# A change to a kernel

A Trainium2 kernel in raw Bass. Each change is traced through the code before it is run; then its result is given, and at the end why.

## The inputs

From the reference program:

~~~python
D_MODEL = 1024
BATCH = 1
SEQ = 256
DEPTH = 2
GRID_W = 64
CTX_LEN = 256
D_FF = 2816
MIX_W = D_MODEL
A_W = MIX_W // 2
B_W = MIX_W - A_W
GMLP_GROUPS = 4
GMLP_CH = A_W // GMLP_GROUPS
GMLP_CHUNK = 128
HGRN_HEADS = 4
HGRN_K = B_W // HGRN_HEADS
HGRN_V = B_W // HGRN_HEADS
HGRN_CHUNK = 64
IN_W = 2 * A_W + 5 * B_W
N_MOD = 9
EPS = 1e-6
POS_THETA = 10000.0
_first_inputs = first_inputs
_narrow_inputs = first_inputs
HEAD_DIM = 128
BLOCK = 128
NEG_INF = -1e30
RET_HEADS = D_MODEL // 256
RET_DK = 128
RET_DV = 256
RET_CHUNK = 128
RET_THETA = 10000.0
SWA_HEADS = D_MODEL // HEAD_DIM
SWA_KV_HEADS = 2
WINDOW = 128
T5_BUCKETS = 32
T5_MAX_DIST = 128
AX_HEADS = D_MODEL // HEAD_DIM
AX_KV_HEADS = 2
AX_THETA = 10000.0
D_FF_2 = 4 * D_MODEL
N_EVEN = (DEPTH + 1) // 2
N_ODD = DEPTH // 2
RET_Q = RET_HEADS * RET_DK
RET_V = RET_HEADS * RET_DV
SWA_Q = SWA_HEADS * HEAD_DIM
SWA_KV = SWA_KV_HEADS * HEAD_DIM
EVEN_IN = 2 * RET_Q + 2 * RET_V + SWA_Q + 2 * SWA_KV
def setup_inputs(seed=0):
    out = dict(first_inputs(seed))
    for name, value in second_inputs(seed + 1).items():
        if name != "x":
            out[name + "_2"] = value
    return out
def setup_inputs(seed=0):
    import zlib
    import numpy as np
    out = dict(_drawn_inputs(seed))
    spreads = {}
    factors = {'norm_mix_2': 3.181,
     'ret_norm_2': 8.0,
     'swa_q_norm_2': 8.0,
     'swa_k_norm_2': 8.0,
     'swa_sink_2': 8.0,
     't5_table_2': 4.087,
     'ax_q_norm_2': 8.0,
     'ax_k_norm_2': 8.0,
     'norm_mlp_2': 3.478}
    for name, (base, spread) in spreads.items():
        noise = np.random.default_rng([zlib.crc32(name.encode()), seed]).standard_normal(out[name].shape)
        drawn = base * np.exp(spread * noise) if base else spread * noise
        out[name] = __import__('jax').numpy.asarray(drawn.astype(out[name].dtype))
    for name, factor in factors.items():
        out[name] = (out[name] * factor).astype(out[name].dtype)
    return out
~~~

## The kernel

This version passes the check below. Parts that the changes do not touch are left out, as marked.

~~~python
from contextlib import ExitStack
import numpy as np
import concourse.bass as bass
from concourse import mybir
from concourse.alu_op_type import AluOpType as ALU
F32 = mybir.dt.float32
F32R = mybir.dt.float32r
U8 = mybir.dt.uint8
ACT = mybir.ActivationFunctionType
AXX = mybir.AxisListType.X
P = 128
D = 1024
KB = D // P
NL = 256
# ... lines 15 to 18 left out
EPS = 1e-6
# ... lines 20 to 22 left out
ADA_START = 16
# ... lines 24 to 36 left out
def plan_slots():
    plan, slot, unit, ada = [], 0, 0, ADA_START
    def phase(kind, slots, units, rate=0, **more):
        nonlocal slot, unit, ada
        plan.append(dict(kind=kind, slot=slot, slots=slots, unit=unit, units=units, ada=ada, rate=rate, **more))
# ... lines 42 to 44 left out
    norm = 0
    def do_norm(**more):
        nonlocal norm
        plan.append(dict(kind="norm", index=norm, slot=slot, unit=unit, ada=ada, **more))
        norm += 1
    def ffn(l, which, rate, tokens):
        do_norm(gain=("g_ffn1", "g_ffn2")[which], layer=l, mods=(0 + 6 * which, 1 + 6 * which), tokens=tokens,
                first=(l == 0 and which == 0))
        for t, nb in enumerate(THIRDS):
# ... lines 54 to 59 stand in the diff
    for l in range(2):
        both, lat = 512, (512 if l == 0 else 256)
        ffn(l, 0, 1, both)
        do_norm(gain="g_mix", layer=l, mods=(3, 4), tokens=both, first=False)
        phase("w_in", 14, 14, 1, tokens=lat, layer=l)
        plan.append(dict(kind="mixer", layer=l, unit=unit))
        plan.append(dict(kind="gate", layer=l, mod=5, half=False, ada=ada))
# ... lines 67 to 70 left out
        plan.append(dict(kind="late_norm", gain=gain, layer=l, final=final))
    for l in range(2):
        do_late_norm("g_mix2", l, final=(l == 0))
        phase("in_even" if l == 0 else "in_odd", 18 if l == 0 else 6, 18 if l == 0 else 6, tokens=256, layer=l)
        plan.append(dict(kind="even" if l == 0 else "odd", slot=slot, unit=unit))
        phase("down", 8 if l == 0 else 4, 4, tokens=256, kin=8, gate=None, layer=l, per=2 if l == 0 else 1, first=True)
        do_late_norm("g_mlp2", l)
        for h in range(2):
            phase("mlp_up", 8, 8, tokens=256, layer=l)
            phase("down", 8, 4, tokens=256, kin=8, gate=None, layer=l, per=2, first=(h == 0))
    for this, after in zip(plan, plan[1:] + [dict(kind=None)]):
# ... lines 82 to 87 stand in the diff
PLAN, SLOTS = plan_slots()
END_UNIT = PLAN[-1]["unit"] + PLAN[-1]["units"]
def shape_constants():
    j = np.arange(P)[:, None]
# ... lines 92 to 102 left out
    sums = np.concatenate(mf + mb + [j > t, j < t] + mask, axis=1).astype(np.float32)
    quarter = D // 4
    freq = (np.float32(10000.0) ** (-np.arange(quarter, dtype=np.float32) / np.float32(quarter))).astype(np.float32)
    tok = np.arange(NL)
# ... lines 107 to 145 left out
        self.eng, self.n, self.squares = eng, {}, 0
    def at(self, sem):
        return self.n.get(id(sem), 0)
    def skip(self, sem, by=1):
        self.n[id(sem)] = self.at(sem) + by
    def take(self, sem, by=1):
        self.skip(sem, by)
        self.eng.wait_ge(sem, self.at(sem))
def build(nc, T):
    ctx = ExitStack()
    with ctx:
# ... lines 157 to 169 left out
        def sem(name):
            return ctx.enter_context(nc.semaphore(name))
        X = place("X", [P, KB, 512])
        aH, aG, aZ, aT = room(32768), room(32768), room(57344), room(8192)
        HH = place("HH", [P, KB, 512], F32R, aH)
        HL = place("HL", [P, KB, 512], F32R, aH + 16384)
        GH = place("GH", [P, KB, 512], F32R, aG)
        GL = place("GL", [P, KB, 512], F32R, aG + 16384)
        aRaw = room(16384)
        RAW = place("RAW", [P, 2, KB, 256], F32, aRaw)
        WH = place("WH", [P, 2, KB, 256], F32R)
        WL = place("WL", [P, 2, KB, 256], F32R)
        ADA = place("ADA", [P, KB, 256])
        RSTD = place("RSTD", [P, 512])
        S2 = place("S2", [P, 2, 512], F32, aT)
        T2 = place("T2", [P, 2, 512], F32, aT + 4096)
# ... lines 186 to 191 left out
        SMALL = place("SMALL", [P, 4, P], F32, aSmall)
        ident, ones, rot_ret, rot_ax = (SMALL[:, i, :] for i in range(4))
        PR = place("PR", [P, PRM_N])
        SC = place("SC", [P, KB, 32], F32, aSmall + 1024)
        MODS = place("MODS", [P, 9, KB, 2])
# ... lines 197 to 200 left out
        DEC = place("DEC", [P, 3, 2, 4])
        SINK = place("SINK", [P, 8, 2])
        SINK8 = place("SINK8", [P, 8])
        LG = place("LG", [P, 3, 8])
        SM = place("SM", [P, 5, 16])
        QS = place("QS", [P, 16])
# ... lines 207 to 213 left out
        HOT = place("HOT", [33, 512], F32, aZ + 13312)
        T5 = place("T5", [33, 8], F32, aZ + 15360)
        BREL = place("BREL", [8, 512], F32, aZ + 15424)
# ... lines 217 to 221 left out
        U, Q, OG = Zfm[:, 0], Zfm[:, 1], Zfm[:, 2]
# ... lines 223 to 228 left out
        E = place("E", [P, 2, 2, 2, 4, P], F32, aH + 16384)
# ... lines 230 to 237 left out
        STATE = [place("ST0", [P, 4, 4, P], F32, aH), place("ST1", [P, 4, 4, P], F32, aH + 8192)]
        QHAT = [STATE[0][:, 2], STATE[1][:, 3]]
        Z2 = place("Z2", [P, 36, NL], F32, aZ)
        VA = Z2[:, 8:16, :].rearrange("p (b c) t -> p b (c t)", b=2)
        DK = place("DK", [P, 4, 512], F32, aZ + 36864)
        TB = place("TB", [P, HEADS, 384], F32, aZ + 36864 + 8192)
        RP = place("RP", [P, 4, 512], F32, aH)
        RY = place("RY", [P, KB, NL], F32, aH + 8192)
        ROT8 = place("ROT8", [P, KB, NL], F32, aH + 16384)
        RRS = place("RRS", [P, 4, NL], F32, aH + 16384)
        SB_ = place("SBS", [P, HEADS, 2, NL], F32, aH)
        PT = place("PT", [P, HEADS, 512], F32, aH + 16384)
        ROT10 = place("ROT10", [P, 10, NL], F32, aH)
        TAB = place("TAB", [P, 2048], F32, aM)
        G2H = GH[:, :, :].rearrange("p a (b t) -> p (a b) t", b=2)
        G2L = GL[:, :, :].rearrange("p a (b t) -> p (a b) t", b=2)
        PSA = ctx.enter_context(nc.psum_tensor("PSA", [P, 8, 512], F32))
        MODP = PSA[:, 7, 0:2 * ADA_HELD]
        ADAR = PSA[:, 7, 256:512]
        def bank(i):
            return PSA[:, i, :]
        scratch = nc.dram_tensor("scratch_bias", (HEADS, P * 513), F32, kind="Internal")
# ... lines 260 to 266 stand in the diff
        par_landed, sums_landed, x_landed = sem("par_landed"), sem("sums_landed"), sem("x_landed")
        hot_landed = sem("hot_landed")
        cond_ready = sem("cond_ready")
        t5_ready, brel_mm, brel_ready = sem("t5_ready"), sem("brel_mm"), sem("brel_ready")
        bias_stored, bias_landed = sem("bias_stored"), sem("bias_landed")
        x_ready = sem("x_ready")
        sq_ready, sq_used = sem("sq_ready"), sem("sq_used")
        var_ready, std_ready = sem("var_ready"), sem("std_ready")
        t_ready, hh_ready, h_ready = sem("t_ready"), sem("hh_ready"), sem("h_ready")
        gh_ready, gl_ready = sem("gh_ready"), sem("gl_ready")
# ... lines 277 to 295 left out
        block = ctx.enter_context(nc.Block())
        LO_CREDIT, BANK_CREDIT, GL_CREDIT = 2, 2, 2
        def repeat(eng, n, body, loop=True, first=0):
            if loop and n > first + 1:
                with eng.Fori(first, n) as i:
                    body(i)
            else:
                for i in range(first, n):
                    body(i)
        def streams(tokens):
            return [(0, slice(0, NL))] + ([(1, slice(NL, 2 * NL))] if tokens == 512 else [])
# ... lines 307 to 312 left out
        def has_ada(ph, it):
            return bool(ph["rate"]) and not (ph["kind"] == "w_in" and ph["ada"] + 2 * it + 1 >= ADA_UNITS)
# ... lines 315 to 368 left out
            def bounds(ph):
                sp.wait_ge(bounds_stored, 16)
                sp.wait_ge(mm_done, ph["slot"])
                rows = bounds_rows.ap().rearrange("(q n) x -> q (n x)", q=3)
                for q in range(2):
                    sp.dma_start(LBT[:, q], rows[q].partition_broadcast(P).rearrange("p (d x) -> p d x", d=2))\
                        .then_inc(lb_landed, 16)
                sp.dma_start(LBK[:], rows[2].partition_broadcast(P).rearrange("p (d x) -> p d x", d=2)).then_inc(lb_landed, 16)
# ... lines 377 to 384 left out
                    def body(it, ph=ph, first=False):
                        for j in range(2):
                            slot = it * 2 + (ph["slot"] + j)
                            if behind_mixer(ph) and it == 1 and j == 0:
                                sp.wait_ge(osum_ready, 4 if ph["layer"] == 0 else 6)
                            if not first:
                                sp.wait_ge(lo_ready[0], slot + 1)
                                sp.wait_ge(lo_ready[1], slot + 1)
                                weight_load(slot, j)
                            if ph["kind"] == "in_even" and it == 2 and j == 0:
                                tables(ph)
                            if ph["kind"] == "w_in" and ph["layer"] == 1 and it == 1 and j == 0:
                                bounds(ph)
                        if has_ada(ph, it):
                            ada_load(ada_group(ph, it))
# ... lines 400 to 410 left out
        def _(pe):
            n = Tally(pe)
            def three(out, a_hi, a_lo, b_hi, b_lo, start, stop):
                pe.matmul(out, a_hi, b_hi, start=start, stop=False)
                pe.matmul(out, a_hi, b_lo, start=False, stop=False)
                return pe.matmul(out, a_lo, b_hi, start=False, stop=stop)
            def slot_half(slot, kb):
                if kb % 4 == 0:
                    pe.wait_ge(lo_ready[kb // 4], slot + (LO_CREDIT + 1))
# ... lines 420 to 429 left out
            def ada_turn(ph, it):
                pe.wait_ge(mods_read, n.at(mods_read))
                pe.wait_ge(ada_landed, it * 16 + 16 * (ph["ada"] // 2 - 6))
                ada_rows(ADAR, ADA)
            def ada_finish(ph, it):
                pe.wait_ge(rows_copied, it + (ph["ada"] // 2 + 1))
                ada_columns(it * 4 + 2 * (ph["ada"] % ADA_HELD), 0)
# ... lines 437 to 460 left out
            def column_sums(out, start=True, stop=True, N=512):
                n.take(sq_ready)
                buf = S2[:, n.squares % 2, 0:N]
                n.squares += 1
# ... lines 465 to 471 stand in the diff
                    column_sums(bank(4)[:, 0:N], kb == 0, kb == KB - 1, N)
                if ph.get("mods"):
                    if ph["first"]:
# ... lines 475 to 478 left out
                    n.skip(mods_read)
            def unit_sums(ph, u):
                for kb in (2 * u, 2 * u + 1):
# ... lines 482 to 487 stand in the diff
                for tb in range(2):
                    mm = pe.matmul(bank(5)[:, 2 * tb:2 * tb + 2], RSTD[0:1, P * tb:P * tb + P], ones[0:1, 0:2],
                                   start=True, stop=True)
                mm.then_inc(rcol_mm, 1)
            def weights_phase(ph, normed, before):
                kind, N = ph["kind"], ph["tokens"]
                hbase = n.at(h_ready)
                loop = kind not in ("w_in", "in_even", "in_odd")
                def h_block(kb):
                    pe.wait_ge(h_ready, hbase + kb + 1)
# ... lines 498 to 500 left out
                def g_block(kb):
                    if kb % g_step == 0:
                        pe.wait_ge(gl_ready, gbase + kb // g_step + 1)
                def body(it, begins=False):
                    for j in range(2):
                        slot = it * 2 + (ph["slot"] + j)
                        pe.wait_ge(bank_read[j], it * 2 + (ph["unit"] + BANK_CREDIT))
# ... lines 508 to 512 left out
                        elif kind == "down":
                            g_hi, g_lo = (G2H, G2L) if ph["gate"] is None else (GH, GL)
                            mm = fm_slot(slot, j, j, N, lambda kb: g_hi[:, kb, 0:N], lambda kb: g_lo[:, kb, 0:N],
                                         nk=ph["kin"], each=g_block if j == 0 else None,
                                         k0=4 if behind_mixer(ph) and not 2 * it + j > 1 else 0)
                        else:
# ... lines 519 to 525 stand in the diff
                            factor_columns()
                        if has_ada(ph, it):
# ... lines 528 to 533 stand in the diff
                        for j in range(2):
                            mm = fm_slot(it * 4 + (ph["slot"] + 2 * v + j), v, j, NL, lambda kb: G2H[:, 8 * j + kb, :],
                                         lambda kb: G2L[:, 8 * j + kb, :], start=(j == 0), stop=(j == 1),
                                         each=(lambda kb: g_block(8 * j + kb)) if v == 0 else None)
                            mm.then_inc(mm_done, 1)
                        if ph["feeds"] and 2 * it + v:
                            unit_sums(ph, 2 * it + v - 1)
                if kind == "down" and ph["per"] == 2:
                    repeat(pe, ph["slots"] // 4, body_of_two_slot_units, ph is not PLAN[-1] and not ph["feeds"])
# ... lines 543 to 548 stand in the diff
                    n.skip(gl_ready, ph["blocks"])
                if kind == "mlp_up":
                    n.skip(gl_ready, 16)
            def read_out(ph):
                for p in range(2):
                    pe.wait_ge(bank_read[p], ph["unit"] + BANK_CREDIT)
# ... lines 555 to 567 left out
            def mixer(ph):
# ... lines 569 to 782 left out
            for i, ph in enumerate(PLAN):
# ... lines 784 to 791 left out
                    attention(ph)
                elif kind == "odd":
                    read_out(ph)
                    attention(ph)
# ... lines 796 to 812 stand in the diff
            def link(ins):
                ins.then_inc(act_chain, 1)
                n.take(act_chain)
            def split_hi(landings, j):
# ... lines 817 to 820 left out
            def after_slot(ph, it, s, body_slots):
                slot0 = ph["slot"] + s
                act.wait_ge(mm_done, it * body_slots + (slot0 + 1))
                if ph is PLAN[-1] and slot0 + body_slots * it + 2 >= SLOTS:
                    return
                split_hi(it * (8 * body_slots) + 16 * ((slot0 + 2) // 2 + 1), slot0 % 2)
            def square(dst_n, src, scale=1.0):
                if n.squares >= 2:
                    act.wait_ge(sq_used, n.squares - 1)
                act.activation(S2[:, n.squares % 2, 0:dst_n], src, ACT.Square, scale=scale).then_inc(sq_ready, 1)
                n.squares += 1
# ... lines 832 to 839 stand in the diff
                        square(N, X[:, kb, 0:N])
                n.take(var_ready)
                act.activation(RSTD[:, 0:N], RSTD[:, 0:N], ACT.Sqrt).then_inc(std_ready, 1)
                if ph["first"]:
                    split_hi(16, 0)
                    split_hi(16, 1)
                for kb in range(KB):
                    n.take(t_ready)
                    for s, t in streams(N):
                        ins = act.activation(HH[:, kb, t], T2[:, kb % 2, t], ACT.Identity,
                                             bias=MODS[:, ph["mods"][0], kb, s:s + 1])
                    ins.then_inc(hh_ready, 1)
            def ffn_up(ph):
                N = ph["tokens"]
                u0 = ph["unit"] + BANK_CREDIT
                def body(it):
                    after_slot(ph, it, 0, 2)
                    act.wait_ge(bank_read[1], it * 2 + u0)
                    for m in range(2):
                        act.activation(S2[:, m, 0:N], bank(m)[:, 0:N], ACT.Silu).then_inc(bank_read[0], 1)
                    after_slot(ph, it, 1, 2)
                    for m in range(2):
                        act.wait_ge(bank_read[1], it * 2 + (u0 + m + 1))
                        act.activation(blk(GH, it * 2 + m, slice(0, N)), T2[:, m, 0:N], ACT.Copy).then_inc(gh_ready, 1)
# ... lines 864 to 868 left out
            def mlp_up(ph):
                before = n.at(dve_to_act)
                def body(it, begins=False):
                    for j in range(2):
                        after_slot(ph, it, j, 2)
                        if begins and j == 0:
                            late_root(ph["late"])
                        c = slice(256 * j, 256 * j + 256)
                        for m in range(2):
                            act.wait_ge(dve_to_act, it * 4 + (before + 1 + 2 * j + m))
                            act.activation(blk(G2H, it * 4 + (2 * j + m), slice(0, NL)), S2[:, m, c], ACT.Square)\
                                .then_inc(gh_ready, 1)
# ... lines 881 to 884 left out
            def feeding_down(ph):
                N, per, late = ph["tokens"], ph["per"], ph["feeds"]
                for u in range(4):
# ... lines 888 to 890 left out
                    for m in range(2):
                        kb = 2 * u + m
                        act.wait_ge(bank_read[v], 2 * it + ph["unit"] + BANK_CREDIT + m + 1)
                        act.activation(HH[:, kb, 0:N], X[:, kb, 0:N], ACT.Copy, scale=late_gain(late, kb)).then_inc(hh_ready, 1)
# ... lines 895 to 901 left out
            def down(ph):
# ... lines 903 to 905 left out
                def body(it):
                    for s in range(2 * ph["per"]):
                        after_slot(ph, it, s, 2 * ph["per"])
                        if ph["squares"] and s % ph["per"] == ph["per"] - 1:
                            v = s // ph["per"]
                            act.wait_ge(bank_read[v], it * 2 + (ph["unit"] + 2 + BANK_CREDIT))
                            for m in range(2):
# ... lines 913 to 918 stand in the diff
            def w_in(ph):
                N, l = ph["tokens"], ph["layer"]
                if l == 0:
                    act.wait_ge(bias_stored, 16)
                    act.wait_ge(bounds_stored, 16)
                for i in range(14):
                    if i < 13:
                        after_slot(ph, i // 2, i % 2, 2)
                    else:
                        act.wait_ge(mm_done, ph["slot"] + 14)
                    j, which = i % 2, i // 2
                    for m in range(2):
                        b = bank(2 * j + m)
                        if which < 4:
                            per = token_major(ph, i) // 2
                            out = Ztm[:, (which + 1) % 4, per * m:per * m + per, 256 * j:256 * j + 256]
                            ins = act.activation(out, b[:, 0:256 * per].rearrange("p (a f) -> p a f", a=per),
                                                 ACT.Gelu_apprx_tanh if which == 3 else ACT.Copy)
                        else:
                            dst, f = {4: (U, ACT.Gelu_apprx_tanh), 5: (Q, ACT.Silu), 6: (OG, ACT.Silu)}[which]
                            ins = act.activation(dst[:, 2 * j + m, 0:N], b[:, 0:N], f)
                        ins.then_inc(bank_read[j], 1)
                    prepare(ph, i)
            def in_proj(ph):
# ... lines 943 to 1062 left out
            def attention(ph):
# ... lines 1064 to 1076 left out
                for half in range(2):
# ... lines 1078 to 1081 left out
                    for i in range(8 * half, 8 * half + 8):
                        h, b = i // 2, i % 2
                        if even:
                            ins = act.activation(SB_[:, h, b, :], SB_[:, h, b, :], ACT.Exp, bias=SM[:, 1, i:i + 1],
                                                 accum_out=SM[:, 3, i:i + 1])
                        else:
                            ins = act.activation(SB_[:, h, b, :], bank(h)[:, NL * b:NL * b + NL], ACT.Exp,
                                                 scale=QS[:, i:i + 1], bias=SM[:, 1, i:i + 1],
                                                 accum_out=SM[:, 3, i:i + 1])
                    ins.then_inc(act_to_dve, 1)
# ... lines 1092 to 1098 left out
            def setup(ph):
# ... lines 1100 to 1102 left out
                n.take(dve_to_act)
                act.activation(LBC[:, 3:5, :], LBC[:, 3:5, :], ACT.Exp).then_inc(act_to_dve, 1)
                n.take(dve_to_act)
                act.activation(LBC[:, 0:2, :], LBC[:, 0:2, :], ACT.Ln).then_inc(act_to_dve, 1)
# ... lines 1107 to 1119 stand in the diff
                elif ph["kind"] in ("even", "odd"):
                    read_out(ph)
                    if ph["kind"] == "even":
                        retention(ph)
# ... lines 1124 to 1137 left out
        def _(dve):
            n = Tally(dve)
            def link(ins):
                ins.then_inc(dve_chain, 1)
                n.take(dve_chain)
# ... lines 1143 to 1146 left out
            def after_slot(ph, it, s, body_slots):
                slot0 = ph["slot"] + s
                if ph is PLAN[-1] and slot0 + body_slots * it + 2 >= SLOTS:
                    return
                split_lo(it * body_slots + (slot0 + 2), slot0 % 2)
            def rows_copy(ph, it):
                if has_ada(ph, it):
                    g = ada_group(ph, it)
                    dve.wait_ge(ada_used, g + 1)
                    dve.tensor_copy(ROWS[:, 0, :], ADAR).then_inc(rows_copied, 1)
# ... lines 1157 to 1163 left out
            def gate(ph):
# ... lines 1165 to 1171 left out
            def inverse_rms(src, dst, width, signal, ready):
                dve.tensor_scalar(dst, src, 1.0 / width, EPS, ALU.mult, ALU.add).then_inc(signal, 1)
                n.take(ready)
                link(dve.reciprocal(dst, dst))
            def norm(ph):
                N, l = ph["tokens"], ph.get("layer", 0)
                mods = ph.get("mods")
                def modulations():
                    dve.wait_ge(ada_done, ph["ada"] // 2)
                    v, b = modulation(l, mods[0])
                    dve.tensor_tensor(MODS[:, mods[0]], v, b, ALU.add)
                    v, b = modulation(l, mods[1])
                    dve.tensor_tensor(MT[:], v, b, ALU.add).then_inc(mods_read, 1)
# ... lines 1185 to 1190 stand in the diff
                inverse_rms(bank(4)[:, 0:N], RSTD[:, 0:N], D, var_ready, std_ready)
                if ph["first"]:
                    for g in range(8):
# ... lines 1194 to 1200 left out
                hbase = n.at(h_ready)
                dve.wait_ge(gl_ready, n.at(gl_ready))
                if hbase:
                    dve.wait_ge(h_ready, hbase)
                def scaled(kb):
                    if kb >= 2:
                        dve.wait_ge(h_ready, hbase + kb - 1)
                    for s, t in streams(N):
                        a = MODS[:, mods[1], kb, s:s + 1]
                        ins = dve.scalar_tensor_tensor(T2[:, kb % 2, t], X[:, kb, t], a, RSTD[:, t], ALU.mult, ALU.mult)
                    ins.then_inc(t_ready, 1)
                def lower(kb):
                    n.take(hh_ready)
                    for s, t in streams(N):
                        ins = dve.scalar_tensor_tensor(HL[:, kb, t], T2[:, kb % 2, t], MODS[:, mods[0], kb, s:s + 1],
                                                       HH[:, kb, t].bitcast(F32), ALU.add, ALU.subtract)
                    ins.then_inc(h_ready, 1)
                scaled(0)
                for kb in range(KB):
                    if kb + 1 < KB:
                        scaled(kb + 1)
                    lower(kb)
# ... lines 1223 to 1228 stand in the diff
                log_lb, log_rest, kept, p0, p1 = (quads[:, i] for i in range(5))
                link(dve.tensor_tensor(kept, lb[:, :, 0], lb[:, :, 1], ALU.max))
                dve.tensor_tensor(p0, lb[:, :, 0], kept, ALU.subtract)
                dve.tensor_tensor(p1, lb[:, :, 1], kept, ALU.subtract).then_inc(dve_to_act, 1)
# ... lines 1233 to 1243 left out
                link(dve.tensor_scalar(p0, kept, 0.0, NEG, ALU.is_le, ALU.mult))
                n.take(act_to_dve)
                dve.tensor_tensor(log_lb, log_lb, p1, ALU.add)
# ... lines 1247 to 1256 stand in the diff
                def body(it):
                    after_slot(ph, it, 0, 2)
                    rows_copy(ph, it)
                    after_slot(ph, it, 1, 2)
                    dve.wait_ge(gl_ready, it * 2 + l0)
                    dve.wait_ge(mm_done, it * 2 + (ph["slot"] + 2))
                    for m in range(2):
                        dve.wait_ge(bank_read[0], it * 2 + (u0 + m + 1))
                        dve.tensor_tensor(T2[:, m, 0:N], S2[:, m, 0:N], bank(2 + m)[:, 0:N], ALU.mult)\
                            .then_inc(bank_read[1], 1)
                    for m in range(2):
                        dve.wait_ge(gh_ready, it * 2 + (g0 + m + 1))
                        rest(blk(GL, it * 2 + m, slice(0, N)), T2[:, m, 0:N], blk(GH, it * 2 + m, slice(0, N)))\
                            .then_inc(gl_ready, 1)
# ... lines 1271 to 1273 left out
            def late_mean(ph):
                n.take(sq_used, 2 * KB if ph["final"] else KB)
                r = RSTD[:, 0:NL]
                if ph["final"]:
# ... lines 1278 to 1280 left out
                    dve.scalar_tensor_tensor(r, r1, EPS, r, ALU.mult, ALU.add).then_inc(var_ready, 1)
                else:
                    dve.tensor_scalar(r, bank(4)[:, 0:NL], 1.0 / D, EPS, ALU.mult, ALU.add).then_inc(var_ready, 1)
# ... lines 1284 to 1288 left out
            def mlp_up(ph):
# ... lines 1290 to 1293 left out
                def body(it, begins=False):
# ... lines 1295 to 1317 left out
            def feeding_down(ph):
                N, per, late = ph["tokens"], ph["per"], ph["feeds"]
                for u in range(4):
# ... lines 1321 to 1324 left out
                    for m in range(2):
                        kb = 2 * u + m
                        x, b = X[:, kb, 0:N], bank(2 * v + m)[:, 0:N]
                        if ph["gate"] is None:
                            ins = dve.tensor_tensor(x, b, x, ALU.add)
                        else:
                            ins = dve.scalar_tensor_tensor(x, b, MODS[:, ph["gate"], kb, 0:1], x, ALU.mult, ALU.add)
                        ins.then_inc(bank_read[v], 1)
                    for m in range(2):
                        kb = 2 * u + m
                        n.take(hh_ready)
                        dve.scalar_tensor_tensor(HL[:, kb, 0:N], X[:, kb, 0:N], late_gain(late, kb), HH[:, kb, 0:N].bitcast(F32),
                                                 ALU.mult, ALU.subtract).then_inc(h_ready, 1)
                    after_slot(ph, it, per * v + per - 1, 2 * per)
                n.skip(h_ready, KB)
            def down(ph):
# ... lines 1341 to 1343 left out
                def body(it):
                    for v in range(2):
                        for s in range(per):
                            after_slot(ph, it, per * v + s, 2 * per)
                        if v == 0:
                            rows_copy(ph, it)
                        dve.wait_ge(mm_done, it * (2 * per) + (ph["slot"] + per * v + per))
                        for m in range(2):
                            for s, t in streams(N):
                                x = blk(X, it * 4 + (2 * v + m), t)
                                if ph["gate"] is None:
                                    ins = dve.tensor_tensor(x, bank(2 * v + m)[:, t], x, ALU.add)
                                else:
                                    a = MODS[:, ph["gate"], bass.ds(it * 4 + (2 * v + m), 1), s:s + 1]\
# ... lines 1358 to 1363 stand in the diff
                    if i < 13:
                        after_slot(ph, i // 2, i % 2, 2)
                    if i % 2 == 0:
                        rows_copy(ph, i // 2)
                    prepare(ph, i)
            def in_proj(ph):
                late = ph["late"]
                late_mean(late)
                for i in range(ph["slots"]):
# ... lines 1373 to 1376 left out
                    if not token_major(ph, i):
                        dve.wait_ge(mm_done, ph["slot"] + i + 1)
                        for m in range(2):
                            dve.tensor_tensor(Z2[:, 2 * i + m, :], bank(2 * j + m)[:, 0:NL], RSTD[:, 0:NL], ALU.mult)\
                                .then_inc(bank_read[j], 1)
# ... lines 1382 to 1571 left out
                def lower(h):
                    n.take(gh_ready)
                    rest(GL[:, 4 + h, 0:N], T2[:, h % 2, 0:N], GH[:, 4 + h, 0:N]).then_inc(gl_ready, 1)
                    n.skip(gl_ready)
# ... lines 1576 to 1625 left out
            def attention(ph):
# ... lines 1627 to 1652 left out
                for half in range(2):
                    n.take(pe_to_dve)
                    c = slice(8 * half, 8 * half + 8)
                    if even:
                        for i in range(8 * half, 8 * half + 8):
                            h, b = i // 2, i % 2
                            ins = dve.scalar_tensor_tensor(SB_[:, h, b, :], bank(h)[:, NL * b:NL * b + NL], QS[:, i:i + 1],
# ... lines 1660 to 1677 left out
                for i in range(4):
                    n.take(gh_ready)
                    rest(G2L[:, g0 + 2 * i:g0 + 2 * i + 2, :], bank(4 + i).rearrange("p (a t) -> p a t", a=2),
                         G2H[:, g0 + 2 * i:g0 + 2 * i + 2, :]).then_inc(gl_ready, 1)
# ... lines 1682 to 1684 left out
            dve.engine_nop().then_inc(bank_read[0], BANK_CREDIT)
            dve.engine_nop().then_inc(bank_read[1], BANK_CREDIT)
            dve.engine_nop().then_inc(gl_ready, GL_CREDIT)
# ... lines 1688 to 1692 left out
            x4 = X[:, :, 0:NL].rearrange("p k (r c) -> p k r c", c=64)
            dve.tensor_tensor(x4[:, 0:4], x4[:, 0:4], POS[:, 0:16].rearrange("p (k r) -> p k r", k=4).unsqueeze(3)
                              .to_broadcast([P, 4, 4, 64]), ALU.add)
            dve.tensor_tensor(x4[:, 4:8], x4[:, 4:8], POS[:, 16:272].rearrange("p (k c) -> p k c", k=4).unsqueeze(2)
# ... lines 1697 to 1703 stand in the diff
                elif ph["kind"] in ("even", "odd"):
                    read_out(ph)
                    if ph["kind"] == "even":
                        retention(ph)
                    attention(ph)
def kernel(**inputs):
# ... lines 1710 to 1712 left out
    def slots(w, cols, k0=0, k1=None):
        w = w[k0:k1]
        out = []
        for c in cols:
            s = np.zeros((P, KB, 256), np.float32)
            part = w[:, c:c + 256]
# ... lines 1719 to 1782 left out
~~~

## The check

Each version is built for the chip and then run in the instruction-level simulator with its race detector on. The run must end, and the outputs must be finite and agree with the reference within bounds. A version can fail by a data race, a semaphore race, a deadlock, NaN or inf, wrong values, a read of memory that it has not written, or a refusal by the build. The simulator fills memory that was never written with NaN and refuses most reads of bytes that still belong to an earlier tile.

## Change 1, to the kernel above

~~~diff
--- before.py
+++ after.py
@@ -54,6 +54,8 @@
             if l + which == 0 and t:
                 plan.append(dict(kind=("", "setup_loads", "setup")[t]))
             phase("ffn_up", nb, nb, rate, tokens=tokens, blocks=nb, layer=l, third=t)
+            if l + which == 0 and t == 2:
+                plan.append(dict(kind="bounds"))
             if t == 0:
                 plan.append(dict(kind="gate", layer=l, mod=2 + 6 * which, half=True, ada=ada))
             phase("down", 4, 4, rate, tokens=tokens, kin=nb, gate=2 + 6 * which, layer=l, per=1, first=(t == 0))
@@ -82,6 +84,12 @@
         this["squares"] = this["kind"] == "down" and after["kind"] == "norm"
         this["feeds"] = after if this["kind"] == "down" and after["kind"] == "late_norm" else None
         after["fed_by"] = this
+    for this in plan:
+        if this["kind"] == "norm":
+            this["by_stream"] = this["tokens"] == 512 and not this["first"]
+    for this, after in zip(plan, plan[1:] + [dict(kind=None)]):
+        this["ends_by_stream"] = after.get("by_stream", False)
+        after["begins_by_stream"] = this.get("by_stream", False)
     for before, this in zip(plan, plan[1:]):
         this["late"] = before if before["kind"] == "late_norm" else None
     return plan, slot
@@ -260,7 +268,7 @@
         bounds_rows = nc.dram_tensor("scratch_bounds", (24, P), F32, kind="Internal")
         w_landed = [sem("w_landed0"), sem("w_landed1")]
         hi_ready, lo_ready = sem("hi_ready"), [sem("lo_ready0"), sem("lo_ready1")]
-        mm_done = sem("mm_done")
+        mm_done, part_done = sem("mm_done"), sem("part_done")
         bank_read = [sem("bank_read0"), sem("bank_read1")]
         ada_landed, zada_landed = sem("ada_landed"), [sem(f"zada_landed{i}") for i in range(7)]
         ada_used, rows_copied, ada_done = sem("ada_used"), sem("rows_copied"), sem("ada_done")
@@ -465,7 +473,7 @@
                 pe.matmul(out, ones, buf, start=start, stop=stop).then_inc(sq_used, 1)
             def norm(ph):
                 N = ph["tokens"]
-                early = 0 if ph["first"] else 6
+                early = 0 if ph["first"] else KB if ph["by_stream"] else 6
                 if ph["first"]:
                     first_rows(0)
                 for kb in range(early, KB):
@@ -482,6 +490,43 @@
                     column_sums(bank(4)[:, 0:ph["tokens"]], kb == 0, bool(ph["feeds"]) and kb == KB - 1, ph["tokens"])
                     if ph["feeds"] and ph["feeds"]["final"]:
                         column_sums(bank(6)[:, 0:ph["tokens"]], kb == 0, kb == KB - 1, ph["tokens"])
+            def stream_sums(u):
+                for kb in (2 * u, 2 * u + 1):
+                    n.take(sq_ready)
+                    buf = S2[:, n.squares % 2, :]
+                    n.squares += 1
+                    for s, t in streams(512):
+                        mm = pe.matmul(bank(5 - s)[:, 0:NL], ones, buf[:, t], start=(kb == 0), stop=False)
+                    mm.then_inc(sq_used, 1)
+            def part_sums(u, s):
+                for kb in (2 * u, 2 * u + 1):
+                    column_sums(bank(5 - s)[:, 0:NL], False, kb == KB - 1, NL)
+            def units_by_stream(ph):
+                kin = ph["kin"]
+                def part(u, s):
+                    j, t = u % 2, streams(512)[s][1]
+                    for m in range(2):
+                        w = slice(P * m, P * m + P)
+                        for kb in range(kin):
+                            if s == 1 and m == 0:
+                                slot_half(ph["slot"] + u, kb)
+                            mm = three(bank(2 * (1 - s) + j)[:, NL * m:NL * m + NL], WH[:, j, kb, w], WL[:, j, kb, w],
+                                       GH[:, kb, t], GL[:, kb, t], kb == 0, kb == kin - 1)
+                    return mm
+                pe.wait_ge(bank_read[0], 2 + ph["unit"] + BANK_CREDIT)
+                part(2, 1).then_inc(part_done, 1)
+                stream_sums(1)
+                if has_ada(ph, 1):
+                    ada_turn(ph, 1)
+                part(3, 1).then_inc(part_done, 1)
+                part_sums(2, 1)
+                if has_ada(ph, 1):
+                    ada_finish(ph, 1)
+                pe.wait_ge(bank_read[1], 2 + ph["unit"] + BANK_CREDIT)
+                part(2, 0).then_inc(mm_done, 1)
+                part_sums(3, 1)
+                part(3, 0).then_inc(mm_done, 1)
+                part_sums(2, 0)
             def factor_columns():
                 pe.wait_ge(r_ready, n.at(r_ready) + 1)
                 n.skip(r_ready)
@@ -519,7 +564,10 @@
                             mm = fm_slot(slot, j, j, N, lambda kb: HH[:, kb, 0:N], lambda kb: HL[:, kb, 0:N], each=each)
                         mm.then_inc(mm_done, 1)
                         if (ph["squares"] or ph["feeds"]) and 2 * it + j:
-                            unit_sums(ph, 2 * it + j - 1)
+                            if ph["ends_by_stream"]:
+                                stream_sums(0)
+                            else:
+                                unit_sums(ph, 2 * it + j - 1)
                         if begins and j == 0:
                             unit_sums(ph["late"]["fed_by"], 3)
                         if ph["late"] and not loop and 2 * it + j == 2:
@@ -528,6 +576,39 @@
                             (ada_finish if j else ada_turn)(ph, it)
                         if kind == "w_in":
                             spatial_gate(ph, jj)
+                def pair_by_stream():
+                    def half(j, s):
+                        slot, t = ph["slot"] + j, streams(512)[s][1]
+                        def block(kb):
+                            if s == 1:
+                                slot_half(slot, kb)
+                            if j == 0:
+                                pe.wait_ge(h_ready, hbase + KB * (1 - s) + kb + 1)
+                        if kind == "w_in":
+                            for r in range(2):
+                                for kb in range(KB):
+                                    if r == 0:
+                                        block(kb)
+                                    tok = slice(P * (2 * s + r), P * (2 * s + r) + P)
+                                    mm = three(bank(2 * j + s)[:, 256 * r:256 * r + 256], HH[:, kb, tok], HL[:, kb, tok],
+                                               WH[:, j, kb, :], WL[:, j, kb, :], kb == 0, kb == KB - 1)
+                            return mm
+                        for kb in range(KB):
+                            block(kb)
+                            for m in range(2):
+                                w = slice(P * m, P * m + P)
+                                mm = three(bank(2 * j + m)[:, t], WH[:, j, kb, w], WL[:, j, kb, w], HH[:, kb, t], HL[:, kb, t],
+                                           kb == 0, kb == KB - 1)
+                        return mm
+                    for j in range(2):
+                        pe.wait_ge(bank_read[j], ph["unit"] + BANK_CREDIT)
+                        half(j, 1)
+                        if j == 0:
+                            part_sums(3, 0)
+                    for j in range(2):
+                        half(j, 0).then_inc(mm_done, 1)
+                        if has_ada(ph, 0):
+                            (ada_finish if j else ada_turn)(ph, 0)
                 def body_of_two_slot_units(it):
                     for v in range(2):
                         pe.wait_ge(bank_read[v], it * 2 + (ph["unit"] + BANK_CREDIT))
@@ -543,6 +624,12 @@
                 elif ph["late"]:
                     body(0, True)
                     repeat(pe, ph["slots"] // 2, body, loop, first=1)
+                elif ph["begins_by_stream"]:
+                    pair_by_stream()
+                    repeat(pe, ph["slots"] // 2, body, loop, first=1)
+                elif ph["ends_by_stream"]:
+                    body(0)
+                    units_by_stream(ph)
                 else:
                     repeat(pe, ph["slots"] // 2, body, loop and not ph["squares"] and not ph["feeds"] and not behind_mixer(ph))
                 if kind == "ffn_up":
@@ -796,17 +883,18 @@
                 elif kind in ("setup_loads", "late_norm"):
                     pass
                 elif kind == "setup":
+                    pe.wait_ge(hot_landed, 32)
+                    pe.matmul(bank(4)[0:8, :], T5[:], HOT[:], start=True, stop=True).then_inc(brel_mm, 1)
+                elif kind == "bounds":
                     pe.wait_ge(lbc_ready, 1)
                     pe.transpose(bank(5)[0:24, 0:P], LBC[:, 0:3, :].rearrange("p q x -> p (q x)"), ident).then_inc(lbr_mm, 1)
-                    pe.wait_ge(hot_landed, 32)
-                    pe.matmul(bank(4)[0:8, :], T5[:], HOT[:], start=True, stop=True).then_inc(brel_mm, 1)
                 elif kind == "gate":
                     n.skip(mods_read)
                 else:
                     normed = PLAN[i - 1]["kind"] in ("norm", "late_norm")
                     weights_phase(ph, normed, PLAN[i - 2 if PLAN[i - 1]["kind"] == "gate" else i - 1]["kind"])
                     if normed:
-                        n.skip(h_ready, KB)
+                        n.skip(h_ready, 2 * KB if PLAN[i - 1].get("by_stream") else KB)
         @block.scalar
         def _(act):
             n = Tally(act)
@@ -832,8 +920,38 @@
             def read_out(ph):
                 for p in range(2):
                     act.wait_ge(bank_read[p], ph["unit"] + BANK_CREDIT)
+            def norm_by_stream(ph):
+                down = ph["fed_by"]
+                def squares(u, s):
+                    t = streams(512)[s][1]
+                    act.wait_ge(bank_read[1 - s], down["unit"] + BANK_CREDIT + 2 + u - 1)
+                    for m in range(2):
+                        square(NL, X[:, 2 * u + m, t])
+                def root(s):
+                    r = RSTD[:, streams(512)[s][1]]
+                    n.take(var_ready)
+                    act.activation(r, r, ACT.Sqrt).then_inc(std_ready, 1)
+                def high(s, kbs):
+                    t = streams(512)[s][1]
+                    for kb in kbs:
+                        n.take(t_ready)
+                        act.activation(HH[:, kb, t], T2[:, kb % 2, t], ACT.Identity,
+                                       bias=MODS[:, ph["mods"][0], kb, s:s + 1]).then_inc(hh_ready, 1)
+                squares(2, 1)
+                squares(3, 1)
+                after_slot(down, 1, 0, 2)
+                root(1)
+                squares(2, 0)
+                after_slot(down, 1, 1, 2)
+                high(1, range(0, 4))
+                squares(3, 0)
+                high(1, range(4, KB))
+                root(0)
+                high(0, range(KB))
             def norm(ph):
                 N = ph["tokens"]
+                if ph["by_stream"]:
+                    return norm_by_stream(ph)
                 if ph["first"]:
                     n.take(x_ready)
                     for kb in range(KB):
@@ -913,6 +1031,10 @@
                                 act.wait_ge(sq_used, it * 4 + (sq0 + 2 * v + m - 1))
                                 act.activation(S2[:, (sq0 + m) % 2, 0:N], blk(X, it * 4 + (2 * v + m), slice(0, N)), ACT.Square)\
                                     .then_inc(sq_ready, 1)
+                if ph["ends_by_stream"]:
+                    body(0)
+                    n.squares += KB // 2
+                    return
                 repeat(act, 2, body, ph is not PLAN[-1])
                 if ph["squares"]:
                     n.squares += KB
@@ -1107,13 +1229,14 @@
                 act.wait_ge(brel_ready, 1)
                 act.dma_start(scratch.ap().rearrange("h (r x) -> h r x", r=P)[:, :, 0:512],
                               BREL[:].unsqueeze(1).to_broadcast([HEADS, P, 512])).then_inc(bias_stored, 16)
+            def bounds(ph):
                 act.wait_ge(lbr_ready, 1)
                 act.dma_start(bounds_rows.ap(), LBR[:]).then_inc(bounds_stored, 16)
             act.wait_ge(par_landed, 48)
             act.wait_ge(gg_ready, 1)
             act.activation(SC[:], SC[:], ACT.Silu).then_inc(cond_ready, 1)
             handlers = {"norm": norm, "ffn_up": ffn_up, "mlp_up": mlp_up, "down": down, "w_in": w_in, "in_even": in_proj,
-                        "in_odd": in_proj, "mixer": mixer, "setup": setup}
+                        "in_odd": in_proj, "mixer": mixer, "setup": setup, "bounds": bounds}
             for ph in PLAN:
                 if ph["kind"] in handlers:
                     handlers[ph["kind"]](ph)
@@ -1185,6 +1308,8 @@
                     n.take(mods_read)
                     g = PRM[ph["gain"]] + KB * l
                     link(dve.scalar_tensor_tensor(MODS[:, mods[1]], MT[:], 1.0, cols(PR[:, g:g + KB], 2), ALU.add, ALU.mult))
+                if ph["by_stream"]:
+                    return norm_by_stream(ph, modulations)
                 if mods and not ph["first"]:
                     modulations()
                 n.take(sq_used, KB)
@@ -1223,6 +1348,67 @@
                 n.skip(h_ready, KB)
                 if ph["first"]:
                     dve.memset(T5[32:33, :], 1.0).then_inc(t5_ready, 1)
+            def norm_by_stream(ph, modulations):
+                down, shift, scale = ph["fed_by"], ph["mods"][0], ph["mods"][1]
+                parts, hbase = n.at(part_done), n.at(h_ready)
+                def evict(u, s):
+                    t, b = streams(512)[s][1], bank(2 * (1 - s) + u % 2)
+                    for m in range(2):
+                        kb = 2 * u + m
+                        ins = dve.scalar_tensor_tensor(X[:, kb, t], b[:, NL * m:NL * m + NL], MODS[:, down["gate"], kb, s:s + 1],
+                                                       X[:, kb, t], ALU.mult, ALU.add)
+                    ins.then_inc(bank_read[1 - s], 1)
+                def mean(s, sums):
+                    n.take(sq_used, sums)
+                    dve.tensor_scalar(RSTD[:, streams(512)[s][1]], bank(5 - s)[:, 0:NL], 1.0 / D, EPS, ALU.mult, ALU.add)\
+                        .then_inc(var_ready, 1)
+                def inverse(s):
+                    n.take(std_ready)
+                    r = RSTD[:, streams(512)[s][1]]
+                    link(dve.reciprocal(r, r))
+                def scaled(s, kb):
+                    t = streams(512)[s][1]
+                    if kb >= 2:
+                        dve.wait_ge(h_ready, hbase + KB * (1 - s) + kb - 1)
+                    dve.scalar_tensor_tensor(T2[:, kb % 2, t], X[:, kb, t], MODS[:, scale, kb, s:s + 1], RSTD[:, t],
+                                             ALU.mult, ALU.mult).then_inc(t_ready, 1)
+                def lower(s, kb):
+                    t = streams(512)[s][1]
+                    n.take(hh_ready)
+                    dve.scalar_tensor_tensor(HL[:, kb, t], T2[:, kb % 2, t], MODS[:, shift, kb, s:s + 1],
+                                             HH[:, kb, t].bitcast(F32), ALU.add, ALU.subtract).then_inc(h_ready, 1)
+                dve.wait_ge(part_done, parts + 1)
+                evict(2, 1)
+                rows_copy(down, 1)
+                dve.wait_ge(part_done, parts + 2)
+                evict(3, 1)
+                n.skip(part_done, 2)
+                modulations()
+                dve.wait_ge(mm_done, down["slot"] + 3)
+                evict(2, 0)
+                mean(1, 8)
+                after_slot(down, 1, 0, 2)
+                dve.wait_ge(gl_ready, n.at(gl_ready))
+                dve.wait_ge(h_ready, hbase)
+                inverse(1)
+                scaled(1, 0)
+                for kb in range(KB):
+                    if kb + 1 < KB:
+                        scaled(1, kb + 1)
+                    if kb == 1:
+                        dve.wait_ge(mm_done, down["slot"] + 4)
+                        evict(3, 0)
+                    lower(1, kb)
+                    if kb == 1:
+                        after_slot(down, 1, 1, 2)
+                mean(0, 4)
+                inverse(0)
+                scaled(0, 0)
+                for kb in range(KB):
+                    if kb + 1 < KB:
+                        scaled(0, kb + 1)
+                    lower(0, kb)
+                n.skip(h_ready, 2 * KB)
             def setup(ph):
                 lb = PR[:, PRM["lb"]:PRM["lb"] + 16].rearrange("p (d r h) -> p d r h", d=2, r=2)
                 quads = LBC[:].rearrange("p q (d h) -> p q d h", d=2)
@@ -1247,10 +1433,11 @@
                 dve.tensor_tensor(log_rest, log_rest, p0, ALU.add).then_inc(lbc_ready, 1)
                 dve.wait_ge(sums_landed, 16)
                 link(dve.tensor_copy(MASK[:], SUMS[:, 18 * P:26 * P].rearrange("p (a f) -> p a f", a=8)))
+                dve.wait_ge(brel_mm, 1)
+                dve.tensor_copy(BREL[:], bank(4)[0:8, :]).then_inc(brel_ready, 1)
+            def bounds(ph):
                 dve.wait_ge(lbr_mm, 1)
                 dve.tensor_copy(LBR[:], bank(5)[0:24, 0:P]).then_inc(lbr_ready, 1)
-                dve.wait_ge(brel_mm, 1)
-                dve.tensor_copy(BREL[:], bank(4)[0:8, :]).then_inc(brel_ready, 1)
             def ffn_up(ph):
                 N = ph["tokens"]
                 u0, g0, l0 = ph["unit"] + BANK_CREDIT, n.at(gh_ready), n.at(gl_ready)
@@ -1358,6 +1545,8 @@
                                         .rearrange("p a s -> p (a s)")
                                     ins = dve.scalar_tensor_tensor(x, bank(2 * v + m)[:, t], a, x, ALU.mult, ALU.add)
                             ins.then_inc(bank_read[v], 1)
+                if ph["ends_by_stream"]:
+                    return body(0)
                 repeat(dve, 2, body, ph is not PLAN[-1])
             def w_in(ph):
                 for i in range(ph["slots"]):
@@ -1697,7 +1886,7 @@
                               .to_broadcast([P, 4, 4, 64]), ALU.add).then_inc(x_ready, 1)
             n.take(x_ready)
             handlers = {"norm": norm, "gate": gate, "ffn_up": ffn_up, "mlp_up": mlp_up, "down": down, "w_in": w_in,
-                        "in_even": in_proj, "in_odd": in_proj, "mixer": mixer, "setup": setup}
+                        "in_even": in_proj, "in_odd": in_proj, "mixer": mixer, "setup": setup, "bounds": bounds}
             for ph in PLAN:
                 if ph["kind"] in handlers:
                     handlers[ph["kind"]](ph)
~~~

### Trace

1. The hunks in order.
- Plan: a `bounds` entry goes between the third `ffn_up` and its `down` in the first FFN.
- Plan flags: `by_stream`, `ends_by_stream` and `begins_by_stream` for every 512-token norm that is not first.
- One new semaphore, `part_done`.
- PE `norm`: `early = KB` for by-stream norms.
- PE: `stream_sums`, `part_sums`, `units_by_stream` (banks 0-3, sums in banks 4 and 5, `sq_used`, `part_done`, `mm_done`).
- PE: `pair_by_stream` for the first two slots of the next phase, and dispatch.
- PE: brel matmul (bank 4) stays in `setup`; the bounds transpose (bank 5) moves. `h_ready` skip becomes 16.
- ACT: `norm_by_stream` (S2, RSTD, HH); `down` stops after `body(0)`; the bounds DMA moves.
- DVE: `norm_by_stream` (X, RSTD, T2, HL), `down` stops after `body(0)`, the LBR copy moves, handlers.

2. Which downs are affected? The norm's `fed_by` is the preceding plan entry, always a `down` with `per=1` and four slots. Let its first unit be u and first slot S. At entry `bank_read[0]` and `[1]` stand at u+2. `body(0)` does units 0 (banks 0,1) and 1 (banks 2,3), leaving both at u+4.

3. Bank reuse in `units_by_stream`. `pe.wait_ge(bank_read[0], 2 + ph["unit"] + BANK_CREDIT)` is u+4, so banks 0,1 are free. `part(2,1)` writes bank 0 and `part(3,1)` bank 1. The wait on `bank_read[1]` at u+4 then frees banks 2 and 3 for stream 0. Each `evict` increments once: `evict(2,1)`, `evict(3,1)` give [0]=u+6; `evict(2,0)`, `evict(3,0)` give [1]=u+6. The next phase has unit u+4 and waits u+6. The totals match.

4. Does a start flag spoil a neighbour in the same bank? The Trainium skill (PSUM) says `first_mm` clears bits over the 2 KiB bank, not data, so only an open group is hurt. In `part`, `m` is outer and `kb` inner: group m=0 ends before m=1 starts. In `pair_by_stream` the s=1 half ends before s=0 starts, and the w_in form has `r` outer. Sums of the two streams are open together but in banks 5 and 4. No open group is cleared.

5. Squares count. ACT: `body(0)` 4 wide ones, `n.squares += KB // 2`, then (2,1), (3,1), (2,0), (3,0), two each: 12. PE takes: `stream_sums(0)` 2, `stream_sums(1)` 2, `part_sums` (2,1), (3,1), (2,0), (3,0): 12, same order. DVE takes 8 then 4. With the first norm's 8, the bases are 8, 20, ...; all even, so buffer parity agrees. `square` waits `sq_used >= n.squares - 1`, meaning the square two earlier was consumed.

6. ACT's reads of X: `squares(2,s)` waits u+2+2+1 = u+5, after `evict(2,s)`; `squares(3,s)` waits u+6, after `evict(3,s)`. Right values for both streams.

7. Can the three queues lock? PE: `part(2,1)`, `stream_sums(1)` (ACT body), `ada_turn`, `part(3,1)`, `part_sums(2,1)`. The last needs ACT `squares(2,1)`, needing `evict(2,1)`, needing `part_done` +1: met. `ada_finish` needs `rows_copy(down,1)`, which follows `evict(2,1)`: met. DVE `modulations` needs `ada_done`, given by that finish; PE needs nothing later from DVE before it. `part(2,0)` raises `mm_done` to S+3. `part_sums(3,1)` needs `evict(3,1)`, which precedes `modulations`. Then `mean(1, 8)` is released.

8. Continuing: ACT `after_slot(down,1,0,2)` waits S+3 and comes before `root(1)`, so DVE's `split_lo` is fed. ACT `squares(2,0)` needs `evict(2,0)`, already before `mean(1)`. PE `part(3,0)` gives S+4 before `part_sums(2,0)`, so ACT's second `after_slot` passes. DVE at kb=1 has supplied t_ready for kb 0,1,2, waits S+4, evicts (3,0), lowers, then `split_lo` for slot S+5. ACT after high 0..3 wants u+6, given at kb=1. DVE `lower(1,4)` waits for ACT's high 4, behind `squares(3,0)`, whose `sq_used` waits (base+9, base+10) come from `part_sums(3,1)`/`(2,0)`. No cycle.

9. Next phase: PE `half(0,1)` waits `h_ready` hbase+1..8, all stream-1 lowers, none depending on `part_sums(3, 0)`. That sum follows, releasing `mean(0, 4)`; `root(0)` and hbase+9..16 follow. `half(1,1)` needs lo of slot S+5, split at kb=1. No cycle here either. PE skips 16 and DVE skips 16.

10. Weight buffers: could WH[:,0] be overwritten while stream 0 of slot S+2 still uses it? `mm_done` is raised only by `part(2,0)`, after both streams. In the pair likewise only `half(j, 0)` signals. `slot_half` is called on the first stream at kb 0 and 4; a short `kin` still hits both.

11. SBUF hazards. `scaled(s,kb)` waits `hbase + KB*(1-s) + kb - 1`, i.e. lower kb-2 done, before reusing T2[kb%2]. Stream 1 and stream 0 use disjoint columns of T2, HH, HL, RSTD. The Trainium skill (VectorE) warns that DVE program order does not protect a read after write. X written by `evict(*,0)` is read by `scaled(0,*)` after `mean(0,4)`, whose `sq_used` depends on those evictions through ACT and PE. X of stream 1 is covered by `mean(1, 8)`. The reciprocal is linked; RSTD passes through `var_ready` and `std_ready`. `modulations` writes mods 3,4 or 6,7 or 0,1 while evictions read gate 2, 5 or 8: distinct.

12. PSUM conflicts: DVE reads bank 0 while PE fills 1; bank 1 while PE fills 2; bank 2 while PE fills 3. `mean(1)` reads bank 4 while PE sums only into bank 5 by then. `mean(0)` reads bank 5 after the last sum. PE's next write there follows stream-0 `h_ready`. Bank 7: rows copy lies between `ada_turn` and `ada_finish`; a later turn waits `mods_read`.

13. Moved bounds work: transpose to bank 5 waits `lbc_ready`, from DVE `setup` earlier. Does `stream_sums(0)` overwrite bank 5 before `LBR` is copied? Its `sq_ready` comes from ACT after `bank_read[0]`, raised by DVE after the copy in program order; VectorE is FIFO. Ordered. The DMA of LBR waits `lbr_ready`; `w_in` on ACT waits `bounds_stored`. `setup` still waits `brel_mm` before reading bank 4. All three engines meet the two entries in plan order.

14. The new entry changes `before` for that `down` from `ffn_up` to `bounds`. It may enter `gbase` or `g_step`, whose lines are left out. `n.skip(gl_ready, ph["blocks"])` still runs at the end of `ffn_up`, so the tally itself is unchanged. This stays a residual risk, not a finding.

15. First pair of `w_in`: tokens 128*(2s+r) go to bank 2j+s, columns 256r. ACT reads `per*m` chunks from bank 2j+m; with four token blocks per=2 and this agrees. For layer 1 it needs four blocks in slots 0 and 1; `token_major` is left out. `spatial_gate` is not called for these slots, and its body is left out as well. Nothing printed contradicts either choice.

16. Unrolled `body(0)` in DVE `down` uses integer indices in `bass.ds(..., 1)`, with offsets 0..3 in range. For a phase of six slots (`THIRDS` is left out) PE's `repeat(..., first=1)` would give `Fori(1, 3)`, trips 1 and 2; w_in is unrolled over 1..6. New operands are legal: DVE takes one PSUM tensor per instruction, and matmul outputs are at most 512 columns.

17. No fault follows from the printed lines. The riskiest new access is PE's sum into bank 5 beside DVE's reads. It is closed by `n.take(sq_ready)` after the LBR copy, and by the final `n.take(sq_used, sums)` before the mean. What remains are the unseen uses of `before`, `token_major` and `spatial_gate`. The forecast is that the version passes.

Verdict before the run: it passes the check (chance of passing: 79 in 100).

### Result

The version passed the check. It also gave the right result on a Trainium2 chip.

## Why change 1 passed

A near version deadlocked:

~~~text
DeadlockException: Deadlock detected!
simulate(): machine quiescent with 18 timeline(s) still parked — deadlock:
  Core 0: ACT waits for DVE, DVE waits for PE, PE waits for ACT.
  The program has branches, so an instruction said to be still to come may never run.
  Core 0: ACT is stuck at I-14771 (Activation, kernel.py:929): var_ready (Sem133) is 1 and must be >= 2. DVE I-17969 (TensorScalarPtr, kernel.py:1359) would add 1, but comes 6 instructions after I-17960, where DVE is stuck; 14 more instructions would add to it.
[cut]
~~~

From that version to this one:

~~~diff
--- before.py
+++ after.py
@@ -517,6 +517,10 @@
                 part(2, 1).then_inc(part_done, 1)
                 stream_sums(1)
+                if has_ada(ph, 1):
+                    ada_turn(ph, 1)
                 part(3, 1).then_inc(part_done, 1)
                 part_sums(2, 1)
+                if has_ada(ph, 1):
+                    ada_finish(ph, 1)
                 pe.wait_ge(bank_read[1], 2 + ph["unit"] + BANK_CREDIT)
                 part(2, 0).then_inc(mm_done, 1)
@@ -1376,4 +1380,5 @@
                 dve.wait_ge(part_done, parts + 1)
                 evict(2, 1)
+                rows_copy(down, 1)
                 dve.wait_ge(part_done, parts + 2)
                 evict(3, 1)
~~~

The place most easily broken is the modulation work inside the first by-stream norm. DVE's `modulations()` does `dve.wait_ge(ada_done, ph["ada"] // 2)` before `mean(1, 8)`, and ACT's `root(1)` waits for that mean. The second trip of the preceding `down` owes one ada group. With that trip split out of the loop, `units_by_stream` must supply the group itself. It does: `ada_turn(ph, 1)`, then `ada_finish(ph, 1)` after `part_sums(2, 1)`, with `rows_copy(down, 1)` on DVE in between. The finish needs nothing that follows `modulations()`.

The near version lacks exactly these lines. Its message has ACT at `var_ready` 1, needing 2: the first norm gave 1, so this is `root(1)` of the first by-stream norm. DVE stands 6 instructions before the TensorScalarPtr that would add to it, likely at the `ada_done` wait; the message does not name that semaphore. PE waits for ACT, likely in `part_sums(2, 0)`, whose `squares(2, 0)` follow `root(1)`. PE's next turn lies in `pair_by_stream`, behind that wait, so the cycle is closed. The rule comes from the code: a group counted in the plan's `ada` must be finished before the wait that counts it. The version that passed was right on the chip.

The trace in hindsight. The forecast was right. Step 7 decided it: "`modulations` needs `ada_done`, given by that finish", with `rows_copy(down,1)` ahead of it.

Step 8 is false in "(base+9, base+10) come from `part_sums(3,1)`/`(2,0)`". The sums reach base+8 after `part_sums(3, 1)`, so both come from `part_sums(2, 0)`. The order still holds, since that sum needs only `squares(2, 0)`, which ACT issues earlier.

Step 2's "four slots" for the mixer's `down`, step 14's `before`, step 15's `token_major` and `spatial_gate`, and step 16's "six slots" rest on left-out lines. The pass settles steps 14 and 15 as doubts about the result; it does not confirm the slot count.

To carry over. When a loop's last trip is moved into a hand-written sequence on several engines, list every side job of the old trip (here, among others, the ada turn, the row copy and the finish) and check that each is issued before the first wait that counts it.
